# A change to a kernel

A Trainium2 kernel in Tile. Each change is traced through the code before it is run; then its result is given, and at the end why.

## The inputs

From the reference program:

~~~python
D_MODEL = 1024
BATCH = 1
SEQ = 512
DEPTH = 1
HEAD_DIM = 64
MIX_WIDTH = D_MODEL
FOX_HEADS = (MIX_WIDTH // 2) // HEAD_DIM
SWA_Q_HEADS = (MIX_WIDTH // 2) // HEAD_DIM
SWA_KV_HEADS = 2
SWA_GROUP = SWA_Q_HEADS // SWA_KV_HEADS
WINDOW = 128
Q_BLOCK = 128
ROPE_THETA = 10000.0
RMS_EPS = 1e-6
FOX_W = FOX_HEADS * HEAD_DIM
SWA_W = SWA_Q_HEADS * HEAD_DIM
SWA_KV_W = SWA_KV_HEADS * HEAD_DIM
IN_SIZES = (FOX_W, FOX_W, FOX_W, FOX_HEADS, FOX_W, SWA_W, SWA_KV_W, SWA_KV_W, SWA_W)
IN_WIDTH = FOX_W * 4 + FOX_HEADS + SWA_W * 2 + SWA_KV_W * 2
MEM_LEN = 256
CONV_CH = D_MODEL
CONV_K = 31
DIFF_HEADS = D_MODEL // 128
DIFF_HEAD_DIM = 64
DIFF_V_DIM = 2 * DIFF_HEAD_DIM
DIFF_WIDTH = DIFF_HEADS * DIFF_V_DIM
X_HEADS = 4
X_HEAD_DIM = D_MODEL // X_HEADS
X_WIDTH = X_HEADS * X_HEAD_DIM
N_BRANCH = 3
IN_SIZES_2 = (
    2 * CONV_CH,
    CONV_CH,
    DIFF_WIDTH,
    DIFF_WIDTH,
    DIFF_WIDTH,
    DIFF_WIDTH,
    X_WIDTH,
    X_WIDTH,
    N_BRANCH * D_MODEL,
)
def setup_inputs(seed=0):
    out = dict(first_inputs(seed))
    for name, value in second_inputs(seed + 1).items():
        if name != "x":
            out[name + "_2"] = value
    return out
def setup_inputs(seed=0):
    import zlib
    import numpy as np
    out = dict(_drawn_inputs(seed))
    spreads = {}
    factors = {'sinks': 8.0,
     'mem_norm_g_2': 8.0,
     'conv_dw_b_2': 8.0,
     'conv_ln_g_2': 15.223,
     'conv_ln_b_2': 37.568,
     'diff_qn_g_2': 6.772,
     'diff_kn_g_2': 5.837,
     'lambda_q2_2': 8.0,
     'lambda_k2_2': 8.0,
     'diff_subln_g_2': 12.602,
     'x_qn_g_2': 8.0,
     'x_kn_g_2': 8.0}
    for name, (base, spread) in spreads.items():
        noise = np.random.default_rng([zlib.crc32(name.encode()), seed]).standard_normal(out[name].shape)
        drawn = base * np.exp(spread * noise) if base else spread * noise
        out[name] = __import__('jax').numpy.asarray(drawn.astype(out[name].dtype))
    for name, factor in factors.items():
        out[name] = (out[name] * factor).astype(out[name].dtype)
    return out
~~~

## The kernel

This version passes the check below. Parts that the changes do not touch are left out, as marked.

~~~python
import math
from contextlib import ExitStack
import numpy as np
import concourse.bass as bass
import concourse.tile as tile
from concourse import mybir
from concourse._compat import with_exitstack
F32 = mybir.dt.float32
F32R = mybir.dt.float32r
I32 = mybir.dt.int32
AF = mybir.ActivationFunctionType
ALU = mybir.AluOpType
AX = mybir.AxisListType
PSUM = bass.MemoryType.PSUM
DRAM = bass.MemoryType.DRAM
P = 128
S = 512
NT = 4
KT = 8
CW = 256
BIG = 1.0e30
# ... lines 22 to 28 stand in the diff
    _o += _w
NVEC = _o
CST = {}
_o = 0
for _n, _w in (("ident", 128), ("ones", 128), ("tri", 512), ("cmask", 512), ("dist", 512), ("swam", 256), ("freq", 32)):
    CST[_n] = (_o, _o + _w)
# ... lines 35 to 41 stand in the diff
    hp = ctx.enter_context(tc.tile_pool(name="hp", bufs=1))
    wp = ctx.enter_context(tc.tile_pool(name="wp", bufs=2))
    dram = ctx.enter_context(tc.tile_pool(name="dram", bufs=1, space=DRAM))
    psm = ctx.enter_context(tc.tile_pool(name="psm", bufs=3, space=PSUM))
    pss = ctx.enter_context(tc.tile_pool(name="pss", bufs=2, space=PSUM))
    pst = ctx.enter_context(tc.tile_pool(name="pst", bufs=2, space=PSUM))
# ... lines 48 to 51 left out
    def V(name, i=None):
        a, b = VEC[name]
        return vec[:, a:b] if i is None else vec[:, a + i:a + i + 1]
# ... lines 55 to 57 left out
    ident, ones = C("ident"), C("ones")
# ... lines 59 to 63 left out
    EPS6, EPS5, HALFPI, ONE = (kc[:, i:i + 1] for i in range(4))
    hh = hp.tile([P, KT, S], F32R, name="hh")
    hl = hp.tile([P, KT, S], F32R, name="hl")
    def f(ap):
        return ap.bitcast(F32)
    nload = [0]
    def load_w(src, w=CW):
        raw = wp.tile([P, KT, w], F32, tag="raw", name="raw", padded_shape=[P, KT, 264])
        nc.sync.dma_start(out=raw, in_=src)
        wh = wp.tile([P, KT, w], F32R, tag="wh", name="wh", padded_shape=[P, KT, 264])
        wl = wp.tile([P, KT, w], F32R, tag="wl", name="wl", padded_shape=[P, KT, 264])
        for q in range(4):
            s = slice(2 * q, 2 * q + 2)
            act.copy(out=wh[:, s], in_=raw[:, s])
# ... lines 78 to 135 stand in the diff
        act.activation(out=t, in_=ps, func=AF.Tanh, scale=0.5)
        dve.scalar_tensor_tensor(out=o, in0=t, scalar=1.0, in1=ps, op0=ALU.add, op1=ALU.mult)
        return o
    def mm_tile():
        return psm.tile([P, 512], F32, tag="mm", name="mm")
    nc.scalar.dma_start(out=vec, in_=A["vec"])
    nc.scalar.dma_start(out=cst, in_=A["cst"])
# ... lines 143 to 150 stand in the diff
    nlam = const.tile([P, 1], F32, name="nlam")
    dws = const.tile([P, 248], F32, name="dws")
    sub8 = const.tile([P, 1], F32, name="sub8")
# ... lines 154 to 163 stand in the diff
        dve.tensor_scalar(out=nsink, in0=V("sinks"), scalar1=-1.0, scalar2=None, op0=ALU.mult)
        dve.tensor_tensor(out=gqk, in0=V("qn"), in1=V("kn"), op=ALU.mult)
        dve.tensor_tensor(out=gxqk, in0=V("xqn"), in1=V("xkn"), op=ALU.mult)
# ... lines 167 to 169 left out
        lt = pa1.tile([P, 2, 64], F32, name="lt")
        ls2 = pa1.tile([P, 2], F32, name="ls2")
        lv = vec[:, la:la + 256].rearrange("p (a b d) -> p a b d", a=2, b=2)
        dve.tensor_tensor(out=lt, in0=lv[:, :, 0, :], in1=lv[:, :, 1, :], op=ALU.mult)
# ... lines 174 to 191 stand in the diff
        def ada(k, c0, c1, acc, o=0):
            a = pa.tile([P, 1024], F32, tag="ada", name="ada", bufs=3)
            nc.scalar.dma_start(out=a, in_=A["w_ada"][k, :, c0:c1])
            d = acc[:, c0 - o:c1 - o]
            if k == 0:
                dve.tensor_scalar(out=d, in0=a, scalar1=cs[:, 0:1], scalar2=None, op0=ALU.mult)
# ... lines 198 to 206 stand in the diff
            cc = slice((c % 4) * 256, (c % 4) * 256 + 256)
            if c < 4:
                act.copy(out=mk[:, :, cc], in_=ps.rearrange("p (t d) -> p t d", t=2))
            else:
# ... lines 211 to 216 stand in the diff
            dve.tensor_reduce(out=kss[:, t, :], in_=sq.rearrange("p (h d) -> p h d", d=256), axis=AX.X, op=ALU.add)
        kr = rsqrt_small(pa1, kss.rearrange("p t h -> p (t h)"), 8, 1.0 / 256, 1e-6, "kr")
# ... lines 219 to 223 left out
            ps = pst.tile([P, 512], F32, tag="tp", name="tpk")
# ... lines 225 to 231 left out
        pm = pss.tile([P, 512], F32, tag="sc", name="pmod")
        for j in range(16):
            pe.matmul(out=pm[:, j:j + 1], lhsT=acc[:, j * P:(j + 1) * P], rhs=ones[:, 0:1], start=True, stop=True)
        mod = pa1.tile([P, 24], F32, name="mod")
        dve.scalar_tensor_tensor(out=mod[:, 0:16], in0=pm[:, 0:16], scalar=0.5, in1=V("b_ada")[:, 0:16], op0=ALU.mult, op1=ALU.add)
        gs = pa1.tile([P, 8], F32, name="gs")
        dve.scalar_tensor_tensor(out=gs, in0=mod[:, 8:16], scalar=1.0, in1=V("g_pre"), op0=ALU.add, op1=ALU.mult)
        for k in range(KT):
            t = pa.tile([P, S], F32, tag="ht", name="ht")
            dve.tensor_scalar(out=t, in0=xt[:, k, :], scalar1=gs[:, k:k + 1], scalar2=mod[:, k:k + 1], op0=ALU.mult, op1=ALU.add)
            act.copy(out=hh[:, k, :], in_=t)
            dve.tensor_tensor(out=hl[:, k, :], in0=t, in1=f(hh[:, k, :]), op=ALU.subtract)
# ... lines 244 to 254 stand in the diff
    stC = ExitStack()
    stR = ExitStack()
# ... lines 257 to 259 left out
    if True:
        stS = ExitStack()
        sw = stS.enter_context(tc.tile_pool(name="sw", bufs=1, reuse_waits="tile"))
        sw2 = stS.enter_context(tc.tile_pool(name="sw2", bufs=1, reuse_waits="tile"))
        wk = stS.enter_context(tc.tile_pool(name="wkS", bufs=2, reuse_waits="tile"))
# ... lines 265 to 292 left out
        cum = pst.tile([P, 512], F32, tag="tp", name="cum")
# ... lines 294 to 299 left out
        act.copy(out=cu[:, 0, :], in_=cum[0:8, :])
# ... lines 301 to 309 left out
        rn = sw.tile([P, NT, 32], F32, name="rn")
# ... lines 311 to 341 left out
            ps = pst.tile([P, 512], F32, tag="tp", name="tpq")
# ... lines 343 to 345 left out
        def q_stack(wk_, ps, sc, tag, bufs=None):
# ... lines 347 to 354 left out
        ps = transposed(lambda t: nat[:, t, 512:640])
# ... lines 356 to 379 left out
                    ps = pss.tile([P, 512], F32, tag="sc", name="sc")
# ... lines 381 to 390 left out
                ph = wk.tile([P, 2, 4, P], F32R, tag="sph", name="sph")
                pl = wk.tile([P, 2, 4, P], F32R, tag="spl", name="spl")
# ... lines 393 to 395 left out
                    tp = pst.tile([P, 512], F32, tag="tp", name="tp")
# ... lines 397 to 451 left out
        def fox_attn(hv, data):
            vh, vl, stacks = data
            for pr in range(2):
                pv = psv.tile([P, 512], F32, tag="pv", name="pv")
                for m in range(2):
# ... lines 457 to 460 left out
                    for n in range(NT):
                        w = (n + 1) * P
                        ps = pss.tile([P, 512], F32, tag="sc", name="sc")
# ... lines 464 to 471 left out
                        tp = pst.tile([P, 512], F32, tag="tp", name="tp")
# ... lines 473 to 487 left out
        fx = stF.enter_context(tc.tile_pool(name="fx", bufs=1, reuse_waits="tile"))
        wk = stF.enter_context(tc.tile_pool(name="wkF", bufs=2, reuse_waits="tile"))
# ... lines 490 to 494 left out
        po = stC.enter_context(tc.tile_pool(name="po", bufs=1, reuse_waits="tile"))
        oh = po.tile([P, KT, S], F32R, name="oh")
        ol = po.tile([P, KT, S], F32R, name="ol")
        for kind, base in (("zb", 4), ("za", 0)):
            for c in range(2):
                w = load_w(A["w1"][W1[f"{kind}{c}"]])
                for j in range(2):
# ... lines 502 to 507 left out
                    dve.tensor_tensor(out=ol[:, m, :], in0=oraw[:, m, :], in1=f(oh[:, m, :]), op=ALU.subtract)
        stR.close()
# ... lines 510 to 539 stand in the diff
        W2["glu", i] = i
    for b, nm in enumerate(("cg", "dq", "dk", "dv", "dg", "xq", "xg", "m0", "m1", "m2")):
        for i in range(4):
            W2[nm, i] = 8 + 4 * b + i
# ... lines 544 to 551 stand in the diff
        def glu(m):
            w = w2("glu", m)
            pa_, pb_ = mm_tile(), mm_tile()
            mm_T(pb_, w, P, hh, hl)
            mm_T(pa_, w, 0, hh, hl)
            t = cvp.tile([P, S], F32, tag="gt", name="glut")
            u = cvp.tile([P, 30 + S], F32, tag="u", name="u", bufs=2)
# ... lines 559 to 569 stand in the diff
                for t in range(2):
                    mm_N(ps[:, t * 256:(t + 1) * 256], w, hh, hl, 2 * tp + t)
                act.copy(out=dst[:, 2 * tp:2 * tp + 2, :], in_=ps.rearrange("p (t d) -> p t d", t=2))
        def nat_norm(srcs, d, tag):
            ns = 1024 // d
            ss = wk.tile([P, len(srcs) * ns], F32, tag=tag + "ss", name="ss")
            for i, x in enumerate(srcs):
                sq = wk.tile([P, 1024], F32, tag="nsq", name="nsq", bufs=1)
# ... lines 578 to 585 left out
            ps = pst.tile([P, 512], F32, tag="tp", name="tpq")
# ... lines 587 to 589 left out
        dp = st.enter_context(tc.tile_pool(name="dp", bufs=2, reuse_waits="tile"))
        def diff_qkv(g):
# ... lines 592 to 594 left out
            for tp in range(2):
                ps = mm_tile()
                for t in range(2):
                    mm_N(ps[:, t * 256:(t + 1) * 256], w, hh, hl, 2 * tp + t)
                pv_ = ps.rearrange("p (t d) -> p t d", t=2)
                act.copy(out=vh[:, 2 * tp:2 * tp + 2, :], in_=pv_)
                dve.tensor_tensor(out=vl[:, 2 * tp:2 * tp + 2, :], in0=pv_, in1=f(vh[:, 2 * tp:2 * tp + 2, :]), op=ALU.subtract)
            qn = dp.tile([P, NT, CW], F32, tag="qn", name="qn")
            kn = dp.tile([P, NT, CW], F32, tag="kn", name="kn")
            nat_raw(w2("dq", g), qn)
            nat_raw(w2("dk", g), kn)
            nat_norm([qn, kn], 64, "dn")
# ... lines 607 to 612 stand in the diff
                pool.tensor_scalar(out=wb, in0=C("dist"), scalar1=2.0 ** -(h + 1), scalar2=None, op0=ALU.mult)
                ps = transposed(qn, hl_ * P)
# ... lines 615 to 635 left out
                for n in range(NT):
# ... lines 637 to 640 left out
                        ps = pss.tile([P, 512], F32, tag="sc", name="sc")
                        pe.matmul(out=ps[:, :w], lhsT=q1[m][:, n * P:w], rhs=k1[m][:, :w], start=True, stop=False)
                        pe.matmul(out=ps[:, :w], lhsT=q1[m][a, n * P:w], rhs=kl[a, :w], start=False, stop=True)
                        p_ = wk.tile([P, S], F32, tag=f"dp{m}", name="dp")
# ... lines 645 to 652 left out
                    tp = pst.tile([P, 512], F32, tag="tp", name="tp")
# ... lines 654 to 658 left out
                pv = psv.tile([P, 512], F32, tag="pv", name="pv")
                for j in range(NT):
# ... lines 661 to 673 stand in the diff
            diff_attn(g, data)
            if g < 3:
                data = diff_qkv(g + 1)
            glu(2 * g + 1)
            if g < 3:
                glu(2 * g + 2)
        def cross(hd):
            qn = dp.tile([P, NT, CW], F32, tag="qn", name="xqn")
            nat_raw(w2("xq", hd), qn)
            nat_norm([qn], 256, "xn")
            kr = dp.tile([P, 2, 256], F32, tag="kl", name="xkr")
            vr = dp.tile([P, 2, 256], F32, tag="xvr", name="xvr", bufs=1)
            nc.scalar.dma_start(out=kr, in_=kT_d[:, 2 * hd:2 * hd + 2, :])
# ... lines 687 to 689 left out
                a = dp.tile([P, 2, 256], F32R, tag=f"{tg}0", name="xh")
                b = dp.tile([P, 2, 256], F32R, tag=f"{tg}1", name="xl")
# ... lines 692 to 702 left out
            for np_ in range(2):
                ps = pss.tile([P, 512], F32, tag="sc", name="sc")
# ... lines 705 to 719 left out
                tp = pst.tile([P, 512], F32, tag="tp", name="tp")
                for kb in range(2):
                    for t in range(2):
                        pe.transpose(out=tp[:, (2 * kb + t) * P:(2 * kb + t + 1) * P], in_=p_[:, t, kb * P:(kb + 1) * P], identity=ident)
                tv = tp.rearrange("p (k q) -> p k q", k=2)
# ... lines 725 to 730 stand in the diff
                for kb in range(2):
                    a, b = sp["v"][0][:, kb, vt * P:(vt + 1) * P], sp["v"][1][:, kb, vt * P:(vt + 1) * P]
# ... lines 733 to 812 stand in the diff
            b = yp.tile([P, S], F32R, tag=f"bl{m}", name="yl", bufs=1)
            act.activation(out=a, in_=yacc[:, m, :], func=AF.Copy, scale=0.5)
            dve.scalar_tensor_tensor(out=b, in0=yacc[:, m, :], scalar=0.5, in1=f(a), op0=ALU.mult, op1=ALU.subtract)
# ... lines 816 to 831 stand in the diff
TWO_PI_PARTS = (_c1, _c2, float(np.float32(2 * math.pi - _c1 - _c2)))
# ... lines 833 to 858 left out
def _layout(inp):
    g = {k: np.asarray(v) for k, v in inp.items()}
    def col(v):
        return v.reshape(-1, P).T
    def bc(v):
# ... lines 864 to 871 stand in the diff
        "lam": bc(np.concatenate([g[n][0] for n in ("lambda_q1_2", "lambda_k1_2", "lambda_q2_2", "lambda_k2_2")])),
# ... lines 873 to 890 left out
    for s in list(o2[1:9]) + [o2[8] + 1024, o2[8] + 2048]:
# ... lines 892 to 899 stand in the diff
        "w_x": _plain(g["w_x_proj_2"][0]), "w_out2": _plain(g["w_out_2"][0]),
    }
def kernel(**inputs):
    import concourse.bacc as bacc
    from concourse.bass_utils import run_bass_kernel_spmd
# ... lines 905 to 913 stand in the diff
~~~

## The check

Each version is built for the chip and then run in the instruction-level simulator with its race detector on. The run must end, and the outputs must be finite and agree with the reference within bounds. A version can fail by a data race, a semaphore race, a deadlock, NaN or inf, wrong values, a read of memory that it has not written, or a refusal by the build. The simulator fills memory that was never written with NaN and refuses most reads of bytes that still belong to an earlier tile. Tile gives a tile its slot at its first write; tiles of one tag take their slots in the order in which the code first writes them, while other ready work may be reordered; a deadlock over slots is found when the kernel is built.

## Change 1, to the kernel above

~~~diff
--- before.py
+++ after.py
@@ -22,7 +22,7 @@
 FMAX = 3.0e38
 VEC = {}
 _o = 0
-for _n, _w in (("c", 8), ("b_ada", 24), ("g_pre", 8), ("g_post", 8), ("norm_g", 8), ("mem_g", 8), ("dw_b", 8),
+for _n, _w in (("c", 8), ("b_ada", 24), ("g_pre", 8), ("dw_b", 8),
                ("ln_g", 8), ("ln_b", 8), ("subln", 1), ("qn", 1), ("kn", 1), ("xqn", 2), ("xkn", 2),
                ("fgate", 8), ("sinks", 8), ("lam", 256), ("dw", 248)):
     VEC[_n] = (_o, _o + _w)
@@ -35,7 +35,7 @@
     _o += _w
 NCST = _o
 @with_exitstack
-def two_block_kernel(ctx: ExitStack, tc: tile.TileContext, A: dict, outT: bass.AP):
+def two_block_kernel(ctx: ExitStack, tc: tile.TileContext, A: dict, out: bass.AP):
     nc = tc.nc
     pe, act, dve, pool = nc.tensor, nc.scalar, nc.vector, nc.gpsimd
     const = ctx.enter_context(tc.tile_pool(name="const", bufs=1))
@@ -78,58 +78,55 @@
             eng = pool if q == 3 else dve
             eng.tensor_tensor(out=wl[:, s], in0=raw[:, s], in1=f(wh[:, s]), op=ALU.subtract)
         return wh, wl
-    def mm_T(ps, w, c0, xh, xl, t0=0, n=S, m=P):
+    def at(x, k):
+        return x[k] if isinstance(x, list) else x[:, k, :]
+    def mm_T(ps, w, c0, xh, xl, m=P):
         wh, wl = w
         for k in range(KT):
             for i, (a, b) in enumerate(((wh, xh), (wh, xl), (wl, xh))):
-                pe.matmul(out=ps, lhsT=a[:, k, c0:c0 + m], rhs=b[:, k, t0:t0 + n],
-                          start=(k == 0 and i == 0), stop=(k == KT - 1 and i == 2))
+                pe.matmul(out=ps, lhsT=a[:, k, c0:c0 + m], rhs=at(b, k), start=(k == 0 and i == 0), stop=(k == KT - 1 and i == 2))
     def mm_N(ps, w, xh, xl, t, n=CW):
         wh, wl = w
         for k in range(KT):
             for i, (a, b) in enumerate(((xh, wh), (xh, wl), (xl, wh))):
-                pe.matmul(out=ps, lhsT=a[:, k, t * P:(t + 1) * P], rhs=b[:, k, 0:n],
-                          start=(k == 0 and i == 0), stop=(k == KT - 1 and i == 2))
-    def rsqrt_small(wk, ss, n, inv, eps, tag):
-        v = wk.tile([P, n], F32, tag=tag + "v", name="rv")
-        y = wk.tile([P, n], F32, tag=tag + "y", name="ry")
-        t = wk.tile([P, n], F32, tag=tag + "t", name="rt")
+                pe.matmul(out=ps, lhsT=at(a, k)[:, t * P:(t + 1) * P], rhs=b[:, k, 0:n], start=(k == 0 and i == 0), stop=(k == KT - 1 and i == 2))
+    def rsqrt_small(wk, ss, n, inv, eps, tag, bufs=None):
+        v = wk.tile([P, n], F32, tag=tag + "v", name="rv", bufs=bufs)
+        y = wk.tile([P, n], F32, tag=tag + "y", name="ry", bufs=bufs)
+        t = wk.tile([P, n], F32, tag=tag + "t", name="rt", bufs=bufs)
+        u = wk.tile([P, n], F32, tag=tag + "u", name="ru", bufs=bufs)
         dve.tensor_scalar(out=v, in0=ss, scalar1=inv, scalar2=eps, op0=ALU.mult, op1=ALU.add)
-        act.activation(out=t, in_=v, func=AF.Ln)
-        act.activation(out=y, in_=t, func=AF.Exp, scale=-0.5)
+        dve.tensor_scalar(out=y.bitcast(I32), in0=v.bitcast(I32), scalar1=-0.5, scalar2=1597463007.0, op0=ALU.mult, op1=ALU.add)
         dve.tensor_tensor(out=t, in0=y, in1=y, op=ALU.mult)
         dve.scalar_tensor_tensor(out=t, in0=t, scalar=-0.5, in1=v, op0=ALU.mult, op1=ALU.mult)
         dve.scalar_tensor_tensor(out=y, in0=t, scalar=1.5, in1=y, op0=ALU.add, op1=ALU.mult)
+        dve.tensor_tensor(out=t, in0=y, in1=y, op=ALU.mult)
+        dve.tensor_tensor(out=t, in0=t, in1=v, op=ALU.mult)
+        dve.tensor_scalar(out=u, in0=t, scalar1=0.375, scalar2=-1.25, op0=ALU.mult, op1=ALU.add)
+        dve.tensor_tensor(out=t, in0=t, in1=u, op=ALU.mult)
+        dve.scalar_tensor_tensor(out=y, in0=t, scalar=1.875, in1=y, op0=ALU.add, op1=ALU.mult)
         return y
-    def rsqrt_wide(wk, ps, n, inv, epsc, eps, tag="rw", bufs=None):
-        y = wk.tile([P, n], F32, tag=tag + "y", name="wy", bufs=bufs)
-        t = wk.tile([P, n], F32, tag=tag + "t", name="wt", bufs=bufs)
-        v = wk.tile([P, n], F32, tag=tag + "v", name="wv", bufs=bufs)
-        act.activation(out=t, in_=ps, func=AF.Ln, scale=inv, bias=epsc)
-        act.activation(out=y, in_=t, func=AF.Exp, scale=-0.5)
-        dve.tensor_scalar(out=v, in0=ps, scalar1=-0.5 * inv, scalar2=-0.5 * eps, op0=ALU.mult, op1=ALU.add)
-        act.activation(out=t, in_=y, func=AF.Square)
-        dve.tensor_tensor(out=t, in0=t, in1=v, op=ALU.mult)
-        dve.scalar_tensor_tensor(out=y, in0=t, scalar=1.5, in1=y, op0=ALU.add, op1=ALU.mult)
-        return y
-    def sum_sq(wk, tiles, n, tag="sq"):
-        acc = None
-        for x in tiles:
-            q = wk.tile([P, n], F32, tag=tag, name="sq", bufs=3)
-            act.activation(out=q, in_=x, func=AF.Square)
-            if acc is None:
-                acc = wk.tile([P, n], F32, tag=tag + "a", name="sqa", bufs=2)
-                first = q
-            elif first is not None:
-                dve.tensor_tensor(out=acc, in0=first, in1=q, op=ALU.add)
-                first = None
-            else:
-                dve.tensor_tensor(out=acc, in0=acc, in1=q, op=ALU.add)
-        return acc
-    def part_sum(acc, n):
-        ps = pst.tile([P, 512], F32, tag="tp", name="psum_sum")
-        pe.matmul(out=ps[:, :n], lhsT=ones, rhs=acc, start=True, stop=True)
-        return ps[:, :n]
+    def rsqrt_wide(wk, sq, inv, eps, tag):
+        ps = pst.tile([P, 512], F32, tag="tp", name="rsum")
+        for t in range(NT):
+            pe.matmul(out=ps[:, t:t + 1], lhsT=sq[:, t * P:(t + 1) * P], rhs=ones[:, 0:1], start=True, stop=True)
+        r = rsqrt_small(wk, ps[:, 0:NT], NT, inv, eps, tag)
+        dg = wk.tile([P, NT, P], F32, tag=tag + "d", name="rdiag", bufs=1)
+        for t in range(NT):
+            dve.tensor_scalar(out=dg[:, t, :], in0=ident, scalar1=r[:, t:t + 1], scalar2=None, op0=ALU.mult)
+        ps = pst.tile([P, 512], F32, tag="tp", name="rbc")
+        for t in range(NT):
+            pe.matmul(out=ps[:, t * P:(t + 1) * P], lhsT=ones, rhs=dg[:, t, :], start=True, stop=True)
+        return ps
+    class low:
+        def __init__(self, by=1000000):
+            self.by = by
+        def __enter__(self):
+            self.was = tc.cur_priority
+            tc.cur_priority = self.was + self.by
+        def __exit__(self, *a):
+            tc.cur_priority = self.was + (tc.cur_priority - self.was - self.by)
+            return False
     def gate2(wk, ps, tag, bufs=2):
         t = wk.tile([P, S], F32, tag=tag + "t", name="gt", bufs=2)
         o = wk.tile([P, S], F32, tag=tag, name="go", bufs=bufs)
@@ -143,8 +140,8 @@
     nc.scalar.dma_start(out=posi, in_=A["pos"])
     kT_d = dram.tile([P, KT, 256], F32, name="kT_d")
     v_d = dram.tile([P, 2, 1024], F32, name="v_d")
-    x1_d = dram.tile([P, KT, S], F32, name="x1_d")
-    gg = const.tile([P, KT], F32, name="gg")
+    x1_d = dram.tile([NT, P, 1024], F32, name="x1_d")
+    ggb = const.tile([P, 1024], F32, name="ggb")
     nsink = const.tile([P, 8], F32, name="nsink")
     gqk = const.tile([P, 1], F32, name="gqk")
     gxqk = const.tile([P, 2], F32, name="gxqk")
@@ -154,10 +151,13 @@
     with ExitStack() as st:
         pa = st.enter_context(tc.tile_pool(name="pa", bufs=2))
         pa1 = st.enter_context(tc.tile_pool(name="pa1", bufs=1))
-        mt = pa1.tile([P, KT, 256], F32, name="mt")
-        nc.sync.dma_start(out=mt, in_=A["memT"])
+        mt = pa.tile([P, 2, 1024], F32, tag="nat2", name="mt")
+        for t in range(2):
+            nc.sync.dma_start(out=mt[:, t, :], in_=A["mem"][t])
+        gb = pa.tile([P, 1024], F32, tag="gb", name="gb")
+        nc.scalar.dma_start(out=gb, in_=A["rows"][:, 0:1024])
+        xns = []
         xt = pa1.tile([P, KT, S], F32, name="xt")
-        nc.sync.dma_start(out=xt, in_=A["xT"])
         cs = pa1.tile([P, 8], F32, name="cs")
         act.activation(out=cs, in_=V("c"), func=AF.Tanh, scale=0.5)
         dve.scalar_tensor_tensor(out=cs, in0=cs, scalar=1.0, in1=V("c"), op0=ALU.add, op1=ALU.mult)
@@ -174,18 +174,28 @@
         dve.tensor_reduce(out=ls2, in_=lt, axis=AX.X, op=ALU.add)
         act.activation(out=ls2, in_=ls2, func=AF.Exp)
         dve.scalar_tensor_tensor(out=nlam, in0=ls2[:, 1:2], scalar=-LAM0, in1=ls2[:, 0:1], op0=ALU.add, op1=ALU.subtract)
-        macc = sum_sq(pa, [mt[:, k, :] for k in range(KT)], 256, tag="msq")
-        mr = rsqrt_wide(pa1, part_sum(macc, 256), 256, 1.0 / 1024, EPS6, 1e-6, tag="mr")
         mh = pa1.tile([P, KT, 256], F32R, name="mh")
         ml = pa1.tile([P, KT, 256], F32R, name="ml")
-        for k in range(KT):
-            dve.scalar_tensor_tensor(out=mt[:, k, :], in0=mt[:, k, :], scalar=V("mem_g", k), in1=mr, op0=ALU.mult, op1=ALU.mult)
-            act.copy(out=mh[:, k, :], in_=mt[:, k, :])
-            dve.tensor_tensor(out=ml[:, k, :], in0=mt[:, k, :], in1=f(mh[:, k, :]), op=ALU.subtract)
-        xacc = sum_sq(pa, [xt[:, k, :] for k in range(KT)], S, tag="xsq")
-        xr = rsqrt_wide(pa1, part_sum(xacc, S), S, 1.0 / 1024, EPS6, 1e-6, tag="mr")
-        for k in range(KT):
-            pool.tensor_tensor(out=xt[:, k, :], in0=xt[:, k, :], in1=xr, op=ALU.mult)
+        def row_norm(x, nt, g):
+            ss = pa.tile([P, nt], F32, tag=f"rn{nt}", name="rnss", bufs=1)
+            for t in range(nt):
+                q = pa.tile([P, 1024], F32, tag="rnq", name="rnq", bufs=1)
+                act.activation(out=q, in_=x[:, t, :], func=AF.Square, accum_out=ss[:, t:t + 1])
+            r = rsqrt_small(pa, ss, nt, 1.0 / 1024, 1e-6, f"rn{nt}", bufs=1)
+            for t in range(nt):
+                if g is None:
+                    dve.tensor_scalar(out=x[:, t, :], in0=x[:, t, :], scalar1=r[:, t:t + 1], scalar2=None, op0=ALU.mult)
+                else:
+                    dve.scalar_tensor_tensor(out=x[:, t, :], in0=x[:, t, :], scalar=r[:, t:t + 1], in1=g, op0=ALU.mult, op1=ALU.mult)
+        row_norm(mt, 2, gb)
+        for k in range(0, KT, 2):
+            ps = mm_tile()
+            for j in range(2):
+                for t in range(2):
+                    pe.transpose(out=ps[:, (2 * j + t) * P:(2 * j + t + 1) * P], in_=mt[:, t, (k + j) * P:(k + j + 1) * P], identity=ident)
+            pv_ = ps.rearrange("p (j q) -> p j q", j=2)
+            act.copy(out=mh[:, k:k + 2, :], in_=pv_)
+            dve.tensor_tensor(out=ml[:, k:k + 2, :], in0=pv_, in1=f(mh[:, k:k + 2, :]), op=ALU.subtract)
         mk = pa1.tile([P, 2, 1024], F32, name="mk")
         kss = pa1.tile([P, 2, 4], F32, name="kss")
         acc = pa1.tile([P, 2048], F32, tag="acc", name="acc")
@@ -198,9 +208,15 @@
             else:
                 dve.scalar_tensor_tensor(out=d, in0=a, scalar=cs[:, k:k + 1], in1=d, op0=ALU.mult, op1=ALU.add)
         for c in range(8):
+            w = load_w(A["w_mem"][c])
+            if c == 0:
+                for tp in range(2):
+                    xn = pa.tile([P, 2, 1024], F32, tag="nat2", name="xn")
+                    for t in range(2):
+                        nc.sync.dma_start(out=xn[:, t, :], in_=A["xn"][2 * tp + t])
+                    xns.append(xn)
             ada(c, 0, 1024, acc)
             ada(c, 1024, 2048, acc)
-            w = load_w(A["w_mem"][c])
             ps = mm_tile()
             for t in range(2):
                 mm_N(ps[:, t * 256:(t + 1) * 256], w, mh, ml, t)
@@ -211,6 +227,14 @@
                 mv = pa.tile([P, 2, 256], F32, tag="mv", name="mv")
                 act.copy(out=mv, in_=ps.rearrange("p (t d) -> p t d", t=2))
                 nc.sync.dma_start(out=v_d[:, :, cc], in_=mv)
+        for tp in range(2):
+            row_norm(xns[tp], 2, None)
+            for k in range(0, KT, 2):
+                ps = mm_tile()
+                for j in range(2):
+                    for t in range(2):
+                        pe.transpose(out=ps[:, (2 * j + t) * P:(2 * j + t + 1) * P], in_=xns[tp][:, t, (k + j) * P:(k + j + 1) * P], identity=ident)
+                act.copy(out=xt[:, k:k + 2, tp * 256:(tp + 1) * 256], in_=ps.rearrange("p (j q) -> p j q", j=2))
         for t in range(2):
             sq = pa.tile([P, 1024], F32, tag="ksq", name="ksq", bufs=1)
             act.activation(out=sq, in_=mk[:, t, :], func=AF.Square)
@@ -244,11 +268,16 @@
         acc2 = pa1.tile([P, 1024], F32, tag="acc", name="acc2", padded_shape=[P, 2048])
         for k in range(KT):
             ada(k, 2048, 3072, acc2, 2048)
-        pm = pss.tile([P, 512], F32, tag="sc", name="pmod2")
-        for j in range(8):
-            pe.matmul(out=pm[:, j:j + 1], lhsT=acc2[:, j * P:(j + 1) * P], rhs=ones[:, 0:1], start=True, stop=True)
-        dve.scalar_tensor_tensor(out=mod[:, 16:24], in0=pm[:, 0:8], scalar=0.5, in1=V("b_ada")[:, 16:24], op0=ALU.mult, op1=ALU.add)
-        dve.tensor_tensor(out=gg, in0=mod[:, 16:24], in1=V("g_post"), op=ALU.mult)
+        gb1 = pa.tile([P, 1024], F32, tag="gb", name="gb1")
+        gb2 = pa.tile([P, 1024], F32, tag="gb", name="gb2")
+        nc.scalar.dma_start(out=gb1, in_=A["rows"][:, 1024:2048])
+        nc.scalar.dma_start(out=gb2, in_=A["rows"][:, 2048:3072])
+        for j in range(2):
+            pm = pss.tile([P, 512], F32, tag="sc", name="pmod2")
+            pe.matmul(out=pm, lhsT=ones, rhs=acc2[:, j * 512:(j + 1) * 512], start=True, stop=True)
+            c_ = slice(j * 512, (j + 1) * 512)
+            dve.scalar_tensor_tensor(out=ggb[:, c_], in0=pm, scalar=0.5, in1=gb1[:, c_], op0=ALU.mult, op1=ALU.add)
+            dve.tensor_tensor(out=ggb[:, c_], in0=ggb[:, c_], in1=gb2[:, c_], op=ALU.mult)
     W1 = {n: i for i, n in enumerate(("qb0", "qb1", "va0", "qa0", "ka0", "va1", "qa1", "ka1", "za0", "za1", "zb0", "zb1"))}
     aq_d = dram.tile([8, 4, S], F32, name="aq_d")
     ak_d = dram.tile([8, 4, S], F32, name="ak_d")
@@ -510,30 +539,47 @@
     with ExitStack() as st:
         yp = st.enter_context(tc.tile_pool(name="yp", bufs=1, reuse_waits="tile"))
         yk = st.enter_context(tc.tile_pool(name="yk", bufs=2, reuse_waits="tile"))
-        xt = yp.tile([P, KT, S], F32, name="xt2")
-        y = yp.tile([P, KT, S], F32, name="y")
-        nc.scalar.dma_start(out=xt, in_=A["xT"])
+        ngb = yp.tile([P, 1024], F32, name="ngb")
+        nc.scalar.dma_start(out=ngb, in_=A["rows"][:, 3072:4096])
         for hf in range(2):
-            ts_ = slice(256 * hf, 256 * hf + 256)
-            for m in range(KT):
-                if m % 2 == 0:
-                    w = load_w(A["w_out"][m // 2])
-                ps = mm_tile()
-                mm_T(ps[:, 0:256], w, (m % 2) * P, oh, ol, t0=256 * hf, n=256)
-                act.copy(out=y[:, m, ts_], in_=ps[:, 0:256])
-            acc = sum_sq(yk, [y[:, m, ts_] for m in range(KT)], 256, tag="ysq")
-            r = rsqrt_wide(yk, part_sum(acc, 256), 256, 1.0 / 1024, EPS6, 1e-6, tag="yr")
-            for m in range(KT):
-                dve.scalar_tensor_tensor(out=y[:, m, ts_], in0=y[:, m, ts_], scalar=gg[:, m:m + 1], in1=r, op0=ALU.mult, op1=ALU.mult)
-                dve.tensor_tensor(out=y[:, m, ts_], in0=y[:, m, ts_], in1=xt[:, m, ts_], op=ALU.add)
-            nc.scalar.dma_start(out=x1_d[:, :, ts_], in_=y[:, :, ts_])
-            acc = sum_sq(yk, [y[:, m, ts_] for m in range(KT)], 256, tag="ysq")
-            r = rsqrt_wide(yk, part_sum(acc, 256), 256, 1.0 / 1024, EPS6, 1e-6, tag="yr")
-            for m in range(KT):
-                t = yk.tile([P, 256], F32, tag="h2t", name="h2t")
-                dve.scalar_tensor_tensor(out=t, in0=y[:, m, ts_], scalar=V("norm_g", m), in1=r, op0=ALU.mult, op1=ALU.mult)
-                act.copy(out=hh[:, m, ts_], in_=t)
-                dve.tensor_tensor(out=hl[:, m, ts_], in0=t, in1=f(hh[:, m, ts_]), op=ALU.subtract)
+            xs = [yk.tile([P, 1024], F32, tag=f"xs{t}", name="xs", bufs=1) for t in range(2)]
+            yg = [yk.tile([P, 1024], F32, tag=f"yg{t}", name="yg") for t in range(2)]
+            ss = yk.tile([P, 2, 2], F32, tag="yss", name="yss")
+            s2 = yk.tile([P, 2], F32, tag="ys2", name="ys2")
+            for t in range(2):
+                nc.scalar.dma_start(out=xs[t], in_=A["xn"][2 * hf + t])
+            for cp in range(2):
+                pt_ = [mm_tile() for t in range(2)]
+                for c in range(2):
+                    w = load_w(A["w_out"][2 * cp + c])
+                    for t in range(2):
+                        mm_N(pt_[t][:, c * 256:(c + 1) * 256], w, oh, ol, 2 * hf + t)
+                for t in range(2):
+                    q = yk.tile([P, S], F32, tag="yq", name="yq")
+                    cs_ = slice(cp * 512, (cp + 1) * 512)
+                    act.activation(out=q, in_=pt_[t], func=AF.Square, accum_out=ss[:, t, cp:cp + 1])
+                    dve.tensor_tensor(out=yg[t][:, cs_], in0=pt_[t], in1=ggb[:, cs_], op=ALU.mult)
+            dve.tensor_tensor(out=s2, in0=ss[:, :, 0], in1=ss[:, :, 1], op=ALU.add)
+            r = rsqrt_small(yk, s2, 2, 1.0 / 1024, 1e-6, "yr")
+            s3 = yk.tile([P, 2], F32, tag="ys3", name="ys3")
+            for t in range(2):
+                dve.scalar_tensor_tensor(out=yg[t], in0=yg[t], scalar=r[:, t:t + 1], in1=xs[t], op0=ALU.mult, op1=ALU.add)
+                nc.scalar.dma_start(out=x1_d[2 * hf + t], in_=yg[t])
+                q = yk.tile([P, 1024], F32, tag="yq2", name="yq2", bufs=1)
+                act.activation(out=q, in_=yg[t], func=AF.Square, accum_out=s3[:, t:t + 1])
+            r = rsqrt_small(yk, s3, 2, 1.0 / 1024, 1e-6, "yr2")
+            for t in range(2):
+                tk = 2 * hf + t
+                hn = yk.tile([P, 1024], F32, tag="hn", name="hn")
+                dve.scalar_tensor_tensor(out=hn, in0=yg[t], scalar=r[:, t:t + 1], in1=ngb, op0=ALU.mult, op1=ALU.mult)
+                for kq in range(2):
+                    ps = pst.tile([P, 512], F32, tag="tp", name="tph")
+                    for k in range(4):
+                        pe.transpose(out=ps[:, k * P:(k + 1) * P], in_=hn[:, (4 * kq + k) * P:(4 * kq + k + 1) * P], identity=ident)
+                    pv_ = ps.rearrange("p (k q) -> p k q", k=4)
+                    d = (slice(None), slice(4 * kq, 4 * kq + 4), slice(tk * P, (tk + 1) * P))
+                    act.copy(out=hh[d], in_=pv_)
+                    dve.tensor_tensor(out=hl[d], in0=pv_, in1=f(hh[d]), op=ALU.subtract)
     stC.close()
     W2 = {}
     for i in range(8):
@@ -544,8 +590,7 @@
     def w2(nm, i):
         return load_w(A["w2"][W2[nm, i]])
     cv_d = dram.tile([P, KT, S], F32, name="cv_d")
-    ox_d = dram.tile([P, KT, S], F32, name="ox_d")
-    od_d = dram.tile([P, KT, S], F32, name="od_d")
+    oxh_d, oxl_d, odh_d, odl_d = (dram.tile([KT, P, S], F32, name=f"o_d{i}") for i in range(4))
     with ExitStack() as st:
         wk = st.enter_context(tc.tile_pool(name="wk2", bufs=2, reuse_waits="tile"))
         cvp = st.enter_context(tc.tile_pool(name="cvp", bufs=2, reuse_waits="tile"))
@@ -559,11 +604,28 @@
             act.activation(out=t, in_=pb_, func=AF.Tanh, scale=0.5)
             dve.memset(u[:, 0:30], 0.0)
             dve.scalar_tensor_tensor(out=u[:, 30:], in0=t, scalar=1.0, in1=pa_, op0=ALU.add, op1=ALU.mult)
-            a = cvp.tile([P, S], F32, tag="cv", name="cv")
-            dve.tensor_scalar(out=a, in0=u[:, 0:S], scalar1=dws[:, m * 31:m * 31 + 1], scalar2=V("dw_b", m), op0=ALU.mult, op1=ALU.add)
-            for j in range(1, 31):
-                dve.scalar_tensor_tensor(out=a, in0=u[:, j:j + S], scalar=dws[:, m * 31 + j:m * 31 + j + 1], in1=a, op0=ALU.mult, op1=ALU.add)
-            nc.scalar.dma_start(out=cv_d[:, m, :], in_=a)
+            with low():
+                a = cvp.tile([P, S], F32, tag="cv", name="cv")
+                dve.tensor_scalar(out=a, in0=u[:, 0:S], scalar1=dws[:, m * 31:m * 31 + 1], scalar2=V("dw_b", m), op0=ALU.mult, op1=ALU.add)
+                for j in range(1, 31):
+                    dve.scalar_tensor_tensor(out=a, in0=u[:, j:j + S], scalar=dws[:, m * 31 + j:m * 31 + j + 1], in1=a, op0=ALU.mult, op1=ALU.add)
+                nc.scalar.dma_start(out=cv_d[:, m, :], in_=a)
+        def spill(o, z, hd, ld, i):
+            a = wk.tile([P, S], F32R, tag="sph", name="sph")
+            b = wk.tile([P, S], F32R, tag="spl", name="spl")
+            dve.scalar_tensor_tensor(out=o, in0=z, scalar=0.5, in1=o, op0=ALU.mult, op1=ALU.mult)
+            act.copy(out=a, in_=o)
+            dve.tensor_tensor(out=b, in0=o, in1=f(a), op=ALU.subtract)
+            nc.scalar.dma_start(out=hd[i], in_=f(a))
+            nc.scalar.dma_start(out=ld[i], in_=f(b))
+        def gates(nm, c):
+            w = w2(nm, c)
+            out = []
+            for j in range(2):
+                ps = mm_tile()
+                mm_T(ps, w, j * P, hh, hl)
+                out.append(gate2(wk, ps, "zg", bufs=3))
+            return out
         def nat_raw(w, dst):
             for tp in range(2):
                 ps = mm_tile()
@@ -607,6 +669,7 @@
             return vh, vl, qn, kn
         def diff_attn(g, data):
             vh, vl, qn, kn = data
+            os_ = []
             for hl_ in range(2):
                 h = 2 * g + hl_
                 wb = wk.tile([P, S], F32, tag="wb", name="wb")
@@ -661,13 +724,16 @@
                     a, b = vh[:, j, hl_ * P:(hl_ + 1) * P], vl[:, j, hl_ * P:(hl_ + 1) * P]
                     for i, (lt_, rt_) in enumerate(((a, pth), (a, ptl), (b, pth))):
                         pe.matmul(out=pv[:, j * P:], lhsT=lt_, rhs=rt_[:, j, j * P:], start=(j == 0 and i == 0), stop=(j == NT - 1 and i == 2))
-                o = wk.tile([P, S], F32, tag="do", name="do")
+                o = wk.tile([P, S], F32, tag="do", name="do", bufs=3)
                 q = wk.tile([P, S], F32, tag="doq", name="doq", bufs=1)
                 act.copy(out=o, in_=pv)
                 act.activation(out=q, in_=o, func=AF.Square)
-                r = rsqrt_wide(wk, part_sum(q, S), S, 1.0 / 128, EPS6, 1e-6, tag="or", bufs=1)
+                r = rsqrt_wide(wk, q, 1.0 / 128, 1e-6, "or")
                 dve.scalar_tensor_tensor(out=o, in0=o, scalar=sub8, in1=r, op0=ALU.mult, op1=ALU.mult)
-                nc.scalar.dma_start(out=od_d[:, h, :], in_=o)
+                os_.append(o)
+            zs = gates("dg", g)
+            for i in range(2):
+                spill(os_[i], zs[i], odh_d, odl_d, 2 * g + i)
         data = diff_qkv(0)
         glu(0)
         for g in range(4):
@@ -725,6 +791,7 @@
                 cs_ = slice(np_ * 256, np_ * 256 + 256)
                 act.copy(out=pth[:, :, cs_], in_=tv)
                 dve.tensor_tensor(out=ptl[:, :, cs_], in0=tv, in1=f(pth[:, :, cs_]), op=ALU.subtract)
+            os_ = []
             for vt in range(2):
                 pv = psv.tile([P, 512], F32, tag="pv", name="pv")
                 cnt = 0
@@ -733,80 +800,91 @@
                     for lt_, rt_ in ((a, pth), (a, ptl), (b, pth)):
                         pe.matmul(out=pv, lhsT=lt_, rhs=rt_[:, kb, :], start=(cnt == 0), stop=(cnt == 5))
                         cnt += 1
-                o = wk.tile([P, S], F32, tag="do", name="xo")
+                o = wk.tile([P, S], F32, tag="do", name="xo", bufs=3)
                 act.copy(out=o, in_=pv)
-                nc.scalar.dma_start(out=ox_d[:, 2 * hd + vt, :], in_=o)
+                os_.append(o)
+            zs = gates("xg", hd)
+            for i in range(2):
+                spill(os_[i], zs[i], oxh_d, oxl_d, 2 * hd + i)
         for hd in range(4):
             cross(hd)
     with ExitStack() as st:
         wk = st.enter_context(tc.tile_pool(name="wk3", bufs=2, reuse_waits="tile"))
         yp = st.enter_context(tc.tile_pool(name="yp3", bufs=1, reuse_waits="tile"))
         yacc = yp.tile([P, KT, S], F32, name="yacc")
-        def branch(i, src_d, gname, wname):
-            bh, bl = [], []
-            raw = yp.tile([P, KT, S], F32, tag="raw3", name="raw3", bufs=1)
-            nc.scalar.dma_start(out=raw, in_=src_d)
-            if i == 0:
-                mu_ps = pst.tile([P, 512], F32, tag="tp", name="mu")
-                s1 = wk.tile([P, S], F32, tag="lns", name="lns", bufs=1)
-                dve.tensor_tensor(out=s1, in0=raw[:, 0, :], in1=raw[:, 1, :], op=ALU.add)
-                for k in range(2, KT):
-                    dve.tensor_tensor(out=s1, in0=s1, in1=raw[:, k, :], op=ALU.add)
-                pe.matmul(out=mu_ps, lhsT=ones, rhs=s1, start=True, stop=True)
-                mu = wk.tile([P, S], F32, tag="lnm", name="lnm", bufs=1)
-                act.activation(out=mu, in_=mu_ps, func=AF.Copy, scale=-1.0 / 1024)
-                for k in range(KT):
-                    (pool if k % 2 else dve).tensor_tensor(out=raw[:, k, :], in0=raw[:, k, :], in1=mu, op=ALU.add)
-                acc = sum_sq(wk, [raw[:, k, :] for k in range(KT)], S, tag="lsq")
-                r = rsqrt_wide(wk, part_sum(acc, S), S, 1.0 / 1024, EPS5, 1e-5, tag="lr", bufs=1)
-                for k in range(KT):
-                    dve.scalar_tensor_tensor(out=raw[:, k, :], in0=raw[:, k, :], scalar=V("ln_g", k), in1=r, op0=ALU.mult, op1=ALU.mult)
-                    act.activation(out=raw[:, k, :], in_=raw[:, k, :], func=AF.Identity, bias=V("ln_b", k))
-                    t = wk.tile([P, S], F32, tag="lt", name="lt")
-                    act.activation(out=t, in_=raw[:, k, :], func=AF.Tanh, scale=0.5)
-                    dve.tensor_scalar(out=t, in0=t, scalar1=1.0, scalar2=0.5, op0=ALU.add, op1=ALU.mult)
-                    pool.tensor_tensor(out=raw[:, k, :], in0=t, in1=raw[:, k, :], op=ALU.mult)
+        def conv_gate():
+            raw = yp.tile([P, KT, S], F32, name="raw3")
+            for k in range(KT):
+                nc.scalar.dma_start(out=raw[:, k, :], in_=cv_d[:, k, :])
+            s1 = wk.tile([P, S], F32, tag="lns", name="lns", bufs=1)
+            dve.tensor_tensor(out=s1, in0=raw[:, 0, :], in1=raw[:, 1, :], op=ALU.add)
+            for k in range(2, KT):
+                dve.tensor_tensor(out=s1, in0=s1, in1=raw[:, k, :], op=ALU.add)
+            mu_ps = pst.tile([P, 512], F32, tag="tp", name="mu")
+            pe.matmul(out=mu_ps, lhsT=ones, rhs=s1, start=True, stop=True)
+            mu = wk.tile([P, S], F32, tag="lnm", name="lnm", bufs=1)
+            act.activation(out=mu, in_=mu_ps, func=AF.Copy, scale=-1.0 / 1024)
+            acc = wk.tile([P, S], F32, tag="lns", name="lna", bufs=1)
+            for k in range(KT):
+                (pool if k % 2 else dve).tensor_tensor(out=raw[:, k, :], in0=raw[:, k, :], in1=mu, op=ALU.add)
+                q = acc if k == 0 else wk.tile([P, S], F32, tag="lnq", name="lnq")
+                act.activation(out=q, in_=raw[:, k, :], func=AF.Square)
+                if k:
+                    dve.tensor_tensor(out=acc, in0=acc, in1=q, op=ALU.add)
+            r = rsqrt_wide(wk, acc, 1.0 / 1024, 1e-5, "lr")
+            for k in range(KT):
+                dve.scalar_tensor_tensor(out=raw[:, k, :], in0=raw[:, k, :], scalar=V("ln_g", k), in1=r, op0=ALU.mult, op1=ALU.mult)
+                act.activation(out=raw[:, k, :], in_=raw[:, k, :], func=AF.Identity, bias=V("ln_b", k))
+                t = wk.tile([P, S], F32, tag="lt", name="lt")
+                act.activation(out=t, in_=raw[:, k, :], func=AF.Tanh, scale=0.5)
+                dve.tensor_scalar(out=t, in0=t, scalar1=1.0, scalar2=0.5, op0=ALU.add, op1=ALU.mult)
+                pool.tensor_tensor(out=raw[:, k, :], in0=t, in1=raw[:, k, :], op=ALU.mult)
             for c in range(4):
-                w = w2(gname, c)
+                w = w2("cg", c)
                 for j in range(2):
                     k = 2 * c + j
                     ps = mm_tile()
                     mm_T(ps, w, j * P, hh, hl)
                     z = gate2(wk, ps, "zg", bufs=2)
                     dve.scalar_tensor_tensor(out=raw[:, k, :], in0=z, scalar=0.5, in1=raw[:, k, :], op0=ALU.mult, op1=ALU.mult)
-                    a = yp.tile([P, S], F32R, tag=f"bh{k}", name="bh", bufs=1)
-                    b = yp.tile([P, S], F32R, tag=f"bl{k}", name="bl", bufs=1)
-                    act.copy(out=a, in_=raw[:, k, :])
-                    dve.tensor_tensor(out=b, in0=raw[:, k, :], in1=f(a), op=ALU.subtract)
-                    bh.append(a)
-                    bl.append(b)
+            return raw
+        def branch(i, src, wname, first):
+            bh, bl = [], []
+            for k in range(KT):
+                a = yp.tile([P, S], F32R, tag=f"bh{k}", name="bh", bufs=1)
+                b = yp.tile([P, S], F32R, tag=f"bl{k}", name="bl", bufs=1)
+                if isinstance(src, tuple):
+                    nc.scalar.dma_start(out=f(a), in_=src[0][k])
+                    nc.scalar.dma_start(out=f(b), in_=src[1][k])
+                else:
+                    act.copy(out=a, in_=src[:, k, :])
+                    dve.tensor_tensor(out=b, in0=src[:, k, :], in1=f(a), op=ALU.subtract)
+                bh.append(a)
+                bl.append(b)
             for c in range(4):
                 wm = w2(f"m{i}", c)
                 gts = []
                 for j in range(2):
                     ps = mm_tile()
                     mm_T(ps, wm, j * P, hh, hl)
-                    t = wk.tile([P, S], F32, tag="mg", name="mg", bufs=3)
+                    t = wk.tile([P, S], F32, tag="mg", name="mg", bufs=4)
                     act.activation(out=t, in_=ps, func=AF.Tanh, scale=0.5)
                     gts.append(t)
-                wh, wl = load_w(A[wname][c])
+                w = load_w(A[wname][c])
                 for j in range(2):
                     m = 2 * c + j
                     ps = mm_tile()
-                    for k in range(KT):
-                        for q, (a, b) in enumerate(((wh, bh), (wh, bl), (wl, bh))):
-                            pe.matmul(out=ps, lhsT=a[:, k, j * P:(j + 1) * P], rhs=b[k], start=(k == 0 and q == 0), stop=(k == KT - 1 and q == 2))
-                    if i == 0:
+                    mm_T(ps, w, j * P, bh, bl)
+                    if first:
                         dve.scalar_tensor_tensor(out=yacc[:, m, :], in0=gts[j], scalar=1.0, in1=ps, op0=ALU.add, op1=ALU.mult)
                     else:
                         t = wk.tile([P, S], F32, tag="mt", name="mt")
                         dve.scalar_tensor_tensor(out=t, in0=gts[j], scalar=1.0, in1=ps, op0=ALU.add, op1=ALU.mult)
                         dve.tensor_tensor(out=yacc[:, m, :], in0=yacc[:, m, :], in1=t, op=ALU.add)
-        branch(0, cv_d, "cg", "w_conv")
-        branch(1, od_d, "dg", "w_diff")
-        branch(2, ox_d, "xg", "w_x")
-        x1 = yp.tile([P, KT, S], F32, tag="raw3", name="x1", bufs=1)
-        nc.scalar.dma_start(out=x1, in_=x1_d)
+        branch(1, (odh_d, odl_d), "w_diff", True)
+        cvr = conv_gate()
+        branch(2, (oxh_d, oxl_d), "w_x", False)
+        branch(0, cvr, "w_conv", False)
         yh, yl = [], []
         for m in range(KT):
             a = yp.tile([P, S], F32R, tag=f"bh{m}", name="yh", bufs=1)
@@ -816,16 +894,16 @@
             yh.append(a)
             yl.append(b)
         for c in range(4):
-            wh, wl = load_w(A["w_out2"][c])
-            for j in range(2):
-                m = 2 * c + j
+            w = load_w(A["w_out2"][c])
+            for tp in range(2):
+                x1 = wk.tile([P, 2, CW], F32, tag="x1", name="x1")
+                nc.scalar.dma_start(out=x1, in_=x1_d[2 * tp:2 * tp + 2, :, c * CW:(c + 1) * CW].rearrange("t p d -> p t d"))
                 ps = mm_tile()
-                for k in range(KT):
-                    for q, (a, b) in enumerate(((wh, yh), (wh, yl), (wl, yh))):
-                        pe.matmul(out=ps, lhsT=a[:, k, j * P:(j + 1) * P], rhs=b[k], start=(k == 0 and q == 0), stop=(k == KT - 1 and q == 2))
-                o = wk.tile([P, S], F32, tag="out", name="out")
-                dve.tensor_tensor(out=o, in0=ps, in1=x1[:, m, :], op=ALU.add)
-                nc.sync.dma_start(out=outT[m], in_=o)
+                for t in range(2):
+                    mm_N(ps[:, t * 256:(t + 1) * 256], w, yh, yl, 2 * tp + t)
+                o = wk.tile([P, 2, CW], F32, tag="out", name="out")
+                dve.tensor_tensor(out=o, in0=ps.rearrange("p (t d) -> p t d", t=2), in1=x1, op=ALU.add)
+                nc.sync.dma_start(out=out[2 * tp:2 * tp + 2, :, c * CW:(c + 1) * CW].rearrange("t p d -> p t d"), in_=o)
 LAM0 = 0.8 - 0.6 * math.exp(-0.3 * 0)
 _c1 = 6.28125
 _c2 = float(np.float32(int((2 * math.pi - _c1) * 2 ** 20) / 2 ** 20))
@@ -864,8 +942,7 @@
         return np.broadcast_to(v.reshape(1, -1), (P, v.size))
     vec = np.empty((P, NVEC), np.float32)
     parts = {
-        "c": col(g["c"][0]), "b_ada": col(g["b_ada"][0]), "g_pre": col(g["g_pre"][0]), "g_post": col(g["g_post"][0]),
-        "norm_g": col(g["norm_g_2"][0]), "mem_g": col(g["mem_norm_g_2"][0]), "dw_b": col(g["conv_dw_b_2"][0]),
+        "c": col(g["c"][0]), "b_ada": col(g["b_ada"][0]), "g_pre": col(g["g_pre"][0]), "dw_b": col(g["conv_dw_b_2"][0]),
         "ln_g": col(g["conv_ln_g_2"][0]), "ln_b": col(g["conv_ln_b_2"][0]), "subln": col(g["diff_subln_g_2"][0]),
         "qn": np.tile(g["diff_qn_g_2"][0], 2)[:, None], "kn": np.tile(g["diff_kn_g_2"][0], 2)[:, None],
         "xqn": col(g["x_qn_g_2"][0]), "xkn": col(g["x_kn_g_2"][0]), "fgate": bc(g["b_fgate"][0]), "sinks": bc(g["sinks"][0]),
@@ -892,8 +969,8 @@
         c2 += [rng(s + i * CW) for i in range(4)]
     return {
         "vec": vec, "cst": _consts(), "pos": np.ascontiguousarray(g["positions"][0].reshape(NT, P).T),
-        "xT": np.ascontiguousarray(g["x"][0].T.reshape(KT, P, S).transpose(1, 0, 2)),
-        "memT": np.ascontiguousarray(g["mem_2"][0].T.reshape(KT, P, 256).transpose(1, 0, 2)),
+        "xn": g["x"][0].reshape(NT, P, 1024), "mem": g["mem_2"][0].reshape(2, P, 1024),
+        "rows": bc(np.concatenate([g["mem_norm_g_2"][0], g["b_ada"][0][2048:], g["g_post"][0], g["norm_g_2"][0]])),
         "w_ada": g["w_ada"][0].reshape(KT, P, 3072),
         "w1": _chunks(w, c1), "w1c": _chunks(w, [c1c])[0], "w_out": _plain(g["w_out"][0]), "w2": _chunks(ww, c2),
         "w_mem": _plain(g["w_mem_kv_2"][0]), "w_conv": _plain(g["w_conv_proj_2"][0]), "w_diff": _plain(g["w_diff_proj_2"][0]),
@@ -905,9 +982,9 @@
     nc = bacc.Bacc("TRN2", target_bir_lowering=False, num_devices=1)
     arrays = {f"in_{k}_dram": np.ascontiguousarray(v) for k, v in _layout(inputs).items()}
     aps = {k[3:-5]: nc.dram_tensor(k, a.shape, mybir.dt.from_np(a.dtype), kind="ExternalInput").ap() for k, a in arrays.items()}
-    out = nc.dram_tensor("out_0_dram", (KT, P, S), F32, kind="ExternalOutput").ap()
+    out = nc.dram_tensor("out_0_dram", (NT, P, 1024), F32, kind="ExternalOutput").ap()
     with tile.TileContext(nc) as tc:
         two_block_kernel(tc, aps, out)
     r = run_bass_kernel_spmd(nc, [arrays], core_ids=[0])
     got = r.results[0]["out_0_dram"]
-    return np.ascontiguousarray(got.reshape(KT * P, S).T)[None]
+    return got.reshape(1, S, 1024)
~~~

### Trace

1. Hunks, in the diff's order.
- `VEC` drops `g_post`, `norm_g`, `mem_g`; output argument renamed.
- `at`, `mm_T`, `mm_N` accept lists; `rsqrt_small` becomes an integer seed plus two polynomial steps; `rsqrt_wide` becomes two PE steps in tag `tp`; `low` shifts `tc.cur_priority`.
- `x1_d` is [4,128,1024]; `ggb` replaces `gg`.
- First stage: `mt` and `xn` in tag `nat2`, row norms, PE transposes into `mh`, `ml`, `xt`; the gate becomes a row broadcast.
- Output projection 1 is token-major (`xs`, `yg`, `hn`).
- Conv taps run at low priority; `spill` and `gates` write four DRAM tiles.
- Last stage: `conv_gate`, branch order 1, 2, 0, token-major output. Host layouts follow.

2. Does the new `rsqrt_small` give 1/sqrt(v)? The seed is `scalar1=-0.5, scalar2=1597463007.0` on int32 views. The Vector engine computes in fp32, as the Trainium skill states, with integers exact only below 2^24. Near 1.6e9 the rounding is at most 64 units, about 1e-5 relative, harmless in a seed that is itself a few percent off. Step one, y(1.5 − 0.5vy²), leaves about 0.002. Step two has t = vy², u = 0.375t − 1.25 and y(1.875 + tu), the cubic (15 − 10t + 3t²)/8, leaving about 1e-8. `t` is rewritten only after its readers, so the values hold.

3. `rsqrt_wide`: for t = 0, `lhsT=sq[:, 0:128]` with `rhs=ones[:, 0:1]` puts 128 token sums in column 0; t = 3 fills column 3. Each `start=True` clears the bank's bits but not its data, so columns 0 to 2 survive. `r` is [128,4]; `dg[:, t, :]` is a diagonal, and ones.T @ diag gives r[n] on every partition, over columns 0 to 511. Two `tp` slots serve the two tiles, and the first is free after `rsqrt_small`'s first instruction. In `in0=o, scalar=sub8, in1=r` only `r` lies in PSUM, as the one-PSUM-input rule demands.

4. Can tag `nat2` (two slots) lock? `mt` takes slot 0, the first `xn` slot 1, the second `xn` slot 0 once `mt`'s transposes have read it. `w_mem` chunk 0 is requested before both. The transposes need `gb`, `ident` and `mm` banks, none waiting on the second `xn`. `gb`, `gb1`, `gb2` over two slots need only `row_norm(mt, 2, gb)` done. No cycle appears.

5. Transposes. For k = 0, `ps` columns (2j+t)·128 hold feature block j, token block t; `"p (j q) -> p j q"` with q = 256 matches `mh[:, 0:2, :]`. The last trip, k = 6, fills blocks 6 and 7. For `xt`, tp = 1 writes columns 256:512. Both halves are written before the `ht` loop reads them.

6. The gate row: `rows` holds mem_norm_g, b_ada[2048:], g_post and norm_g, 1024 each; `gb`, `gb1`, `gb2`, `ngb` read 0, 1024, 2048, 3072. ones.T @ acc2 sums over partitions, and 0.5·pm + b_ada times g_post equals the old `gg`. No printed line reads the dropped `VEC` names.

7. Projection 1, hf = 0, cp = 0: two `mm` banks held out of three, chunks 0 and 1 fill columns 0:256 and 256:512. The second group's `start` comes after the first group has finished, so cleared bits cost nothing. `ss[:, t, cp]` gets all four cells before `s2`. `yg·r + xs` is the old residual. `hf = 1` writes `xs` again in one slot and waits for the first trip's adds. `hh[d]` covers k blocks 0:4 and 4:8 for tokens tk·128, so all 512 columns are written.

8. Low priority: `u` and `cv` have two slots. glu(2) needs u(0) back, and u(0)'s reader is the delayed tap chain. That chain needs `u`, `dws`, a `cv` slot and its DMA, nothing from glu(2). While glu(2) holds two `mm` banks, the taps remain ready work. `__exit__` reduces to cur − by, restoring the counter. `cv_d[:, k, :]` in `conv_gate` is a tracked read of a DRAM tile, so it waits for each tap chain's store.

9. `do` has three slots: two held in `os_`, one spare. `gates` takes two of three `zg` slots and its `mm` banks drain without `spill`. `spill` writes `a` and `b` before their DMAs; heads 2g+i for g = 0..3 cover rows 0 to 7 of `odh_d` and `odl_d`, and `cross` covers the other pair. F32R bytes go out and back through `f(...)`, so no DMA casts.

10. Last stage: `lna` shares `lns`, one slot, freed by the mean matmul; its first write, k = 0's Square, follows `mu`. `branch(1, ..., True)` writes all eight `yacc` blocks before the adding branches. `bh`/`bl` slots turn over per branch. The rbc bank `r` is held over eight readers while `tp` keeps a second slot. `x1` reads [2,128,256] as [128,2,256], matching `o` and the output.

11. Space in this stage is near the limit. Bytes: `vec` 2364, `cst` 8320, `ggb` 4096, `dws` 992, `hh`+`hl` 32768, `wp` 6·8448 = 50688, sum 99228. `yp3`: 65536. `wk3`: 2048 + 2048 + 4096 + 2048 + 256 + seven double 2 KiB tags (28672: lt, zgt, zg, mt, x1, out and half of `mg`) + the other half of `mg` 4096 = 43264. Total 208028 against about 212,800, leaving about 4,800 for the few small constants: it fits.

12. `wk2` grows: zg 10 KiB, sph/spl 8, `do` 2, diagonal 2, less 6 for the old `or` tiles, plus 4 for `ggb`: about 20 KiB. Its deciding tiles (`pth`, `q1`, `vh`) are on omitted lines, so no total can be formed. This stays an open risk of refusal.

13. Weighing: no fault follows from printed lines. The riskiest new access is the delayed `cv` chain against `u` reuse, closed by its dependence on nothing that waits for it. The remaining doubt is `wk2` space. The forecast is a pass.

Verdict before the run: it passes the check (chance of passing: 66 in 100).

### Result

The version was refused by the build.

~~~text
ValueError: Not enough space for pool "dp" with 54 kb per partition, max_allocated=0 in MemoryType.SB. There was 36.40625 kb per partition left
  Pool allocated at kernel.py:652
  line 987, in kernel: two_block_kernel(tc, aps, out)
~~~

## Trying a fix

Step 12 left this refusal open: its growth of about 20 KiB in `wk2` leaves `dp` 36.40625 KiB, while `dp` asks 54, so 17.59375 must go. A repair must drop spare slots: `qn`, `kn`, `sph`, `spl`, `gt` lose one each, as do `zg` and `do`; `doq` shares the `ord` slot.

~~~diff
--- before.py
+++ after.py
@@ -600,5 +600,5 @@
             mm_T(pb_, w, P, hh, hl)
             mm_T(pa_, w, 0, hh, hl)
-            t = cvp.tile([P, S], F32, tag="gt", name="glut")
+            t = cvp.tile([P, S], F32, tag="gt", name="glut", bufs=1)
             u = cvp.tile([P, 30 + S], F32, tag="u", name="u", bufs=2)
             act.activation(out=t, in_=pb_, func=AF.Tanh, scale=0.5)
@@ -612,6 +612,6 @@
                 nc.scalar.dma_start(out=cv_d[:, m, :], in_=a)
         def spill(o, z, hd, ld, i):
-            a = wk.tile([P, S], F32R, tag="sph", name="sph")
-            b = wk.tile([P, S], F32R, tag="spl", name="spl")
+            a = wk.tile([P, S], F32R, tag="sph", name="sph", bufs=1)
+            b = wk.tile([P, S], F32R, tag="spl", name="spl", bufs=1)
             dve.scalar_tensor_tensor(out=o, in0=z, scalar=0.5, in1=o, op0=ALU.mult, op1=ALU.mult)
             act.copy(out=a, in_=o)
@@ -625,5 +625,5 @@
                 ps = mm_tile()
                 mm_T(ps, w, j * P, hh, hl)
-                out.append(gate2(wk, ps, "zg", bufs=3))
+                out.append(gate2(wk, ps, "zg", bufs=2))
             return out
         def nat_raw(w, dst):
@@ -662,6 +662,6 @@
                 act.copy(out=vh[:, 2 * tp:2 * tp + 2, :], in_=pv_)
                 dve.tensor_tensor(out=vl[:, 2 * tp:2 * tp + 2, :], in0=pv_, in1=f(vh[:, 2 * tp:2 * tp + 2, :]), op=ALU.subtract)
-            qn = dp.tile([P, NT, CW], F32, tag="qn", name="qn")
-            kn = dp.tile([P, NT, CW], F32, tag="kn", name="kn")
+            qn = dp.tile([P, NT, CW], F32, tag="qn", name="qn", bufs=1)
+            kn = dp.tile([P, NT, CW], F32, tag="kn", name="kn", bufs=1)
             nat_raw(w2("dq", g), qn)
             nat_raw(w2("dk", g), kn)
@@ -725,6 +725,6 @@
                     for i, (lt_, rt_) in enumerate(((a, pth), (a, ptl), (b, pth))):
                         pe.matmul(out=pv[:, j * P:], lhsT=lt_, rhs=rt_[:, j, j * P:], start=(j == 0 and i == 0), stop=(j == NT - 1 and i == 2))
-                o = wk.tile([P, S], F32, tag="do", name="do", bufs=3)
-                q = wk.tile([P, S], F32, tag="doq", name="doq", bufs=1)
+                o = wk.tile([P, S], F32, tag="do", name="do", bufs=2)
+                q = wk.tile([P, S], F32, tag="ord", name="doq", bufs=1)
                 act.copy(out=o, in_=pv)
                 act.activation(out=q, in_=o, func=AF.Square)
@@ -745,5 +745,5 @@
                 glu(2 * g + 2)
         def cross(hd):
-            qn = dp.tile([P, NT, CW], F32, tag="qn", name="xqn")
+            qn = dp.tile([P, NT, CW], F32, tag="qn", name="xqn", bufs=1)
             nat_raw(w2("xq", hd), qn)
             nat_norm([qn], 256, "xn")
@@ -801,5 +801,5 @@
                         pe.matmul(out=pv, lhsT=lt_, rhs=rt_[:, kb, :], start=(cnt == 0), stop=(cnt == 5))
                         cnt += 1
-                o = wk.tile([P, S], F32, tag="do", name="xo", bufs=3)
+                o = wk.tile([P, S], F32, tag="do", name="xo", bufs=2)
                 act.copy(out=o, in_=pv)
                 os_.append(o)
~~~

`qn` and `kn` give 8 KiB, `sph` and `spl` 4, and `zg`, `do`, `gt` and the shared `ord` slot 2 each: 20 KiB against 17.59375 needed. Every reuse waits only for earlier readers: `diff_qkv(g + 1)` follows `diff_attn(g)`, both held `do` and `zg` tiles end in `spill`, and `rdiag` follows the sums over `q`. Left-out uses of these tags, or a numeric or ordering fault hidden by the refusal, remain the main risk. Chance of passing: 76 in 100.

The patched version passed the check.

The run confirms that 20 KiB suffices; it tested no hunk alone, and the patched version was not run on a chip. The patch cures the fault for the check. It gives up the second `qn`, `kn`, `gt`, `sph` and `spl` buffers and the third `zg` and `do`, so `diff_qkv(g + 1)` refills `qn` only after `diff_attn(g)` has read it. "20 KiB in `wk2`" is wrong: 16 are there, 4 are `ggb` in `const`. "A repair must drop spare slots" is too strict: any edit that brings the pools open at that point within the partition would also clear this refusal.

## Why change 1 failed

Pools open at the same time have to fit in a partition together, and here the pool opened last is refused for what the earlier ones took; the Trainium skill puts usable SBUF at about 208 KiB per partition. `dp` itself was not enlarged by any printed line. Before the change the earlier pools took about 20 KiB less, which covered the shortfall with roughly 2.4 KiB to spare.

On a chip. The build refuses this version, so no program exists and nothing reaches a chip.

The trace in hindsight. Step 12 met the cause and dropped it: "so no total can be formed". Its sum of about 20 KiB is right for `wk2` and `const` together, but step 13 forecast a pass without summing the rest. Both steps put the doubt on `wk2` alone; the pool refused was `dp`, opened after it.

Printed lines nearly give the total. Step 11's base is 99228, `cvp` 12528. In `wk2`, `nsq`, `do`, `doq`, the diagonal, `zgt`, `zg`, `sph`, `spl`, `wb`, `dp0`, `dp1` make 45056. The indexing `rt_[:, j, j * P:]` suggests at least 16384 for `pth` and `ptl` together. That is 173196, leaving about 39,600 of about 212,800 before small tiles.

In `dp`, at its `bufs=2`, `qn` and `kn` take 16384, `kl` 4096, `vh` and `vl`, read off their indexing, 16384, and four 512-wide `q1`/`k1` tiles 16384; `xvr`, at one slot, takes 2048. The sum is 55296, which is 54 KiB. That `vh`, `vl`, `q1` and `k1` lie in `dp` is inferred, since the lines that make them are not printed. On these figures `dp` asks about 15,700 bytes more than the roughly 39,600 left, so step 13's "no fault follows from printed lines" leaned on a sum that was never tried.

Step 11's arithmetic holds, but it summed only the last stage, whose roughly 4,800 bytes of room say nothing about this one.

To carry over. When a change makes any SBUF pool larger, by a tag, a slot or a wider tile, add up all the pools that are open together in each stage where that pool is open; infer shapes from the indexing where the `tile` call is not printed, rather than leaving the sum open.
